# Two-layer trunk with gated mixer, rotary attention and SiLU-gated feed-forward

A Trainium2 kernel in Tile, and a series of changes to it. Each change is traced through the code, then its result is given.

The kernel carries 256 tokens as two blocks of 128 rows in `hres` through a gated mixer, an attention layer and a feed-forward block after each. The weights that `Weights` loads are fetched in fp32 by the sync queue and split into high and low fp16 parts on the scalar and vector engines, and each product with them is formed as three fp16 matmuls accumulated in PSUM. Activations are split in the same way, and those passed to `flip16` are transposed into place by DMA. `Pace` and `Chain` are build-time Python that decides where in the instruction streams each evacuation step is issued; the tile framework supplies the semaphores and slots. Residual sums are added from PSUM into `hres`, and the last feed-forward block stores them through `orow`.

## The inputs

The reference program's inputs, by name, type and shape:

~~~text
x: float32 [1, 256, 1024]
positions: int32 [1, 256]
norm_mix: float32 [2, 1024]
norm_ffn: float32 [2, 1024]
ffn_w_in: float32 [2, 1024, 5632]
ffn_w_out: float32 [2, 2816, 1024]
a_w_in: float32 [1, 1024, 3080]
a_b_gates: float32 [1, 8]
a_g_out: float32 [1, 4, 256]
a_w_out: float32 [1, 1024, 1024]
b_w_in: float32 [1, 1024, 3072]
b_g_q: float32 [1, 128]
b_g_k: float32 [1, 128]
b_w_out: float32 [1, 1024, 1024]
c_w_in: float32 [0, 1024, 6144]
c_g_out: float32 [0, 4, 512]
c_w_out: float32 [0, 2048, 1024]
d_w_in: float32 [0, 1024, 2048]
d_conv_w: float32 [0, 4, 1024]
d_conv_b: float32 [0, 1024]
d_w_gates: float32 [0, 4, 256, 512]
d_b_gates: float32 [0, 4, 512]
d_lru: float32 [0, 1024]
d_w_out: float32 [0, 1024, 1024]
~~~

## The kernel

This version passes the check below. Parts that the changes do not touch are left out, as marked.

~~~python
import heapq
import math
from contextlib import ExitStack
import numpy as np
import concourse.bass as bass
import concourse.tile as tile
from concourse import mybir
from concourse._compat import with_exitstack
F32 = mybir.dt.float32
F16 = mybir.dt.float16
BF16 = mybir.dt.bfloat16
I32 = mybir.dt.int32
AF = mybir.ActivationFunctionType
ALU = mybir.AluOpType
AX = mybir.AxisListType
PSUM = bass.MemoryType.PSUM
P = 128
D = 1024
KD = D // P
S = 256
NT = S // P
EPS = 1e-6
BIG = -1.0e30
WS = 2048.0
AS = 16.0
HS = 1.0 / 4.0
PS = AS * WS
A_H, A_DK, A_DV = 4, 128, 256
A_SQ, A_SV = A_H * A_DK, A_H * A_DV
B_H, B_DH = 8, 128
ROPE_HALF = 16
ROPE_THETA = 500000.0
D_FF = 2816
NFF = D_FF // P
PSC = 1024.0
PA = 16.0
KS = 16.0
A_SCALE = PA * A_DK ** -0.5 / (AS * AS)
DL = {"warm": 10, "warm2": 1, "headn": 1.87}
RAWBUFS, WBUFS = 5, 8
START = [
# ... lines 42 to 55 left out
class Pace:
    def __init__(self):
        self.now, self.jobs, self.n, self.busy, self.hook = 0.0, [], 0, False, None
        self.free = dict(ACT=0.0, DVE=0.0, POOL=0.0, DMA=0.0)
        self.input = self.end = 0.0
        self.chains, self.waiting = [], []
    def work(self, engine, us, lag=0.1):
        self.free[engine] = max(self.now, self.free[engine], self.input) + us
        self.end = self.free[engine] + lag
        if self.input:
            self.input = self.end
    def due(self, engine, us):
        return any(c.todo[0][0] == engine and c.ready < self.now + max(us, c.margin) for c in self.chains if c.todo)
    def when(self, test, fn):
        job = [0.0, 0, fn]
        self.waiting.append((test, job))
        return job
    def later(self, us, fn):
        job = [self.now + us, self.n, fn]
        self.n += 1
        heapq.heappush(self.jobs, job)
        return job
    def finish(self, job):
        if job[2] is not None:
            fn, job[2] = job[2], None
            busy, self.busy = self.busy, True
            fn()
            self.busy = busy
    def spend(self, us):
        self.now += us
        if self.busy:
            return
        if self.hook is not None:
            self.hook()
        for test, job in list(self.waiting):
            if job[2] is None or test():
                self.waiting.remove((test, job))
                self.finish(job)
        while self.jobs and self.jobs[0][0] <= self.now:
            self.finish(heapq.heappop(self.jobs))
class Chain:
    def __init__(self, pace, todo, lands=False, margin=-9.0):
        self.margin = margin
        self.pace, self.todo, self.lands, self.ready, self.then = pace, list(todo), lands, pace.end, None
        pace.chains.append(self)
        self.arm()
    def arm(self):
        self.job = self.pace.later(self.ready - 0.3 - self.pace.now, self.step)
    def step(self):
# ... lines 105 to 111 left out
        else:
            pace.chains.remove(self)
            if self.then is not None:
                self.then()
    def finish(self):
        while self.todo:
            self.pace.finish(self.job)
    def through(self):
        return not self.todo and self.pace.now >= self.ready
class Engine:
    COST = dict(ACT=(0.14, 1270.0), DVE=(0.1, 960.0), POOL=(0.15, 440.0))
    def __init__(self, engine, name, pace):
        self.engine, self.name, self.pace = engine, name, pace
    def __getattr__(self, op):
        fn = getattr(self.engine, op)
        if not callable(fn) or "dma" in op:
            return fn
        def run(*args, **kw):
            n = max(math.prod(x.shape[1:]) for x in list(args) + list(kw.values()) if hasattr(x, "shape"))
            a, b = self.COST[self.name]
            us = a + n / b + (0.1 if kw.get("accum_out") is not None else 0.0)
            if kw.get("op") == ALU.pow:
                us = 0.43 + 0.15 * n
            self.pace.work(self.name, us)
            return fn(*args, **kw)
        return run
class Counted:
    def __init__(self, nc, pace):
        self.nc, self.vector, self.scalar, self.gpsimd = (
            nc, Engine(nc.vector, "DVE", pace), Engine(nc.scalar, "ACT", pace), Engine(nc.gpsimd, "POOL", pace))
    def __getattr__(self, name):
        return getattr(self.nc, name)
def in_queue_order(tc):
    last = {}
    for i in list(tc.nc.cur_bb.bb.instructions):
        if i.engine in last:
            tc.add_manual_dep(i, last[i.engine].name,
                              mybir.DependencyInfo(mybir.DependencyClass.NoSync, mybir.DependencyReason.DATA),
                              reason="queue order")
        last[i.engine] = i
@with_exitstack
def trunk(ctx: ExitStack, tc: tile.TileContext, a: dict, out: bass.AP):
    pace = Pace()
    nc = Counted(tc.nc, pace)
    const = ctx.enter_context(tc.tile_pool(name="const", bufs=1))
    wpool = ctx.enter_context(tc.tile_pool(name="wpool", bufs=1))
    act = ctx.enter_context(tc.tile_pool(name="act", bufs=2))
    small = ctx.enter_context(tc.tile_pool(name="small", bufs=4))
    px = ctx.enter_context(tc.tile_pool(name="px", bufs=4, space=PSUM))
    py = ctx.enter_context(tc.tile_pool(name="py", bufs=4, space=PSUM))
    def xbank(name):
        return px.tile([P, 512], F32, tag="x", name=name)
    def ybank(name):
        return py.tile([P, 512], F32, tag="y", name=name)
    def mm(dst, lhsT, rhs, start, stop):
        nc.tensor.matmul(dst, lhsT, rhs, start=start, stop=stop)
    wa, wb = a["a_w_in"][0], a["b_w_in"][0]
    VCOL, OCOL, GCOL = 2 * A_SQ, 2 * A_SQ + A_SV, 2 * A_SQ + 2 * A_SV
    SB = B_H * B_DH
    def k4(raw):
        return raw.rearrange("p (k n) -> p k n", k=4)
    def in_rows(w, col, half):
        rows = w[half * 512:(half + 1) * 512, col:col + 512].rearrange("(k p) n -> p k n", p=P)
        return lambda raw: [(k4(raw)[:, k, :], rows[:, k, :]) for k in range(4)]
    def ffn_rows(w, f, half):
        src = [w[half * 512:(half + 1) * 512, g * D_FF + f * 256:g * D_FF + (f + 1) * 256].rearrange("(k p) n -> p k n", p=P)
               for g in range(2)]
        return lambda raw: [(k4(raw)[:, 2 * k:2 * k + 2, g * 256:(g + 1) * 256], src[g][:, 2 * k:2 * k + 2, :])
                            for k in range(2) for g in range(2)]
    def out_rows(w, i):
        rows = w[i * 256:(i + 1) * 256, :].rearrange("(k p) n -> p k n", p=P)
        return lambda raw: [(raw[:, (2 * k + n) * 512:(2 * k + n + 1) * 512], rows[:, k, n * 512:(n + 1) * 512])
                            for k in range(2) for n in range(2)]
# ... lines 185 to 192 left out
    class Weights:
        def __init__(self):
            self.raws, self.parts = [], []
            self.highs = self.lows = self.taken = self.freed = 0
            self.owed, self.landed, self.split = 0, {}, {}
            self.quarters = []
        def load(self, whole=True):
            i = len(self.raws)
            raw = wpool.tile([P, 2048], F32, tag="raw", bufs=RAWBUFS, name=f"raw{i}")
            self.raws.append(raw)
            self.quarters += [(i, view, src) for view, src in specs[i](raw)]
            while whole and self.quarters:
                self.quarter()
        def quarter(self):
            i, view, src = self.quarters.pop(0)
            nc.sync.dma_start(view, src)
            pace.work("DMA", 0.73)
            self.landed[i] = pace.end + 2.2
        def half(self, n):
            return slice(n % 2 * 1024, (n % 2 + 1) * 1024)
        def high(self):
            i, sl = self.highs // 2, self.half(self.highs)
            if i == len(self.parts):
                self.parts.append([wpool.tile([P, 2048], F16, tag=f"w{x}", bufs=WBUFS, name=f"w{x}{i}") for x in "hl"])
            nc.scalar.activation(self.parts[i][0][:, sl], self.raws[i][:, sl], AF.Copy, scale=WS)
            self.split[self.highs] = pace.end
            self.highs += 1
        def low(self):
            i, sl = self.lows // 2, self.half(self.lows)
            h, l = self.parts[i]
            nc.vector.scalar_tensor_tensor(l[:, sl], self.raws[i][:, sl], WS, h[:, sl], op0=ALU.mult, op1=ALU.subtract)
            self.lows += 1
            self.owed += 1 - self.lows % 2
        def load_owed(self, whole=False):
            if self.owed and len(self.raws) < len(specs):
                self.load(whole)
                self.owed -= 1
        def loaded(self, i):
            return i < len(self.raws) and not any(q[0] <= i for q in self.quarters) and self.landed.get(i, 0.0) < pace.now + 0.3
# ... lines 232 to 257 left out
        def take_k(self, n, k):
            ps = [(h.rearrange("p (k n) -> p k n", k=k), l.rearrange("p (k n) -> p k n", k=k)) for h, l in self.take(n)]
            return [(h[:, j, :], l[:, j, :]) for h, l in ps for j in range(k)]
        def free(self, n):
            self.freed += n
    ws = Weights()
    ident = const.tile([P, P], F32, name="ident")
# ... lines 265 to 267 left out
    rows_mix = const.tile([KD, P], F32, name="rows_mix")
    zero16 = act.tile([P, 1024], F16, tag="n16", bufs=2, name="zero16")[:, 0:512]
    nc.vector.memset(zero16, 0.0)
    zerob = const.tile([P, P], BF16, name="zerob")
    nc.gpsimd.memset(zerob, 0.0)
    mhalf = const.tile([P, 8], F32, name="mhalf")
    nc.vector.memset(mhalf, -0.5)
    hres = [const.tile([P, D], F32, name=f"x{t}") for t in range(NT)]
# ... lines 276 to 280 left out
    for half in range(2):
        raw = wpool.tile([P, 2048], F32, tag="raw", bufs=RAWBUFS, name=f"raw{half}")
# ... lines 283 to 291 left out
    def gain_cols(name, rows, n):
        b = ybank(name)
        nc.tensor.transpose(b[:, 0:n], rows[0:n, :], ident[0:n, 0:n])
        cols = const.tile([P, n], F32, name=f"cols_{name}")
        return b, cols
    def bcast_row(dst, src, n):
        nc.gpsimd.dma_start(dst, bass.AP(tensor=src.tensor, offset=src.offset, ap=[[0, P], [1, n]]))
    def new_u(name):
        both = act.tile([P, KD, 2, S], F16, tag="u16", bufs=1, name=f"u16_{name}")
        return both[:, :, 0, :], both[:, :, 1, :], both
    def square_half(t, n, ss):
        junk = act.tile([P, 512], F32, tag="junk", bufs=1, name="junk")
        nc.scalar.activation(junk, hres[t][:, n * 512:(n + 1) * 512], AF.Square, accum_out=ss[:, n:n + 1])
    def residual_half(t, n, bank, scale, ss=None):
        sl = slice(n * 512, (n + 1) * 512)
        def add():
            nc.vector.scalar_tensor_tensor(hres[t][:, sl], bank, scale, hres[t][:, sl], op0=ALU.mult, op1=ALU.add)
        if ss is None:
            add()
            return None
        pace.end = pace.now + 0.15
        return Chain(pace, [("DVE", add), ("ACT", lambda: square_half(t, n, ss))], True, 1.25)
    def new_ss(t):
        return small.tile([P, 2], F32, name="ss")
    def after(chain, fn):
        chain.heirs = []
        chain.then = lambda: chain.heirs.append(fn())
    def rms_factor(ss):
        s1 = small.tile([P, 1], F32, name="s1")
        nc.vector.tensor_scalar(s1, ss[:, 0:1], ss[:, 1:2], D * EPS, op0=ALU.add, op1=ALU.add)
        r = small.tile([P, 1], F32, name="r")
        pace.input = pace.end
        nc.gpsimd.tensor_tensor(r, s1, mhalf[:, 0:1], op=ALU.pow)
        pace.input, pace.free["DVE"] = 0.0, pace.free["POOL"]
        return r
    def gain_row(src):
        grow = act.tile([P, D], F32, tag="grow", bufs=1, name="grow")
        bcast_row(grow, src, D)
        return grow
    def norm(name, t, ss, grow, u, sums):
        un = act.tile([P, D], F32, tag="u", name=f"u_{name}{t}")
        c = math.sqrt(D) * AS
        r, halves = [], []
        def factor():
            sums[0].finish()
            r.append(rms_factor(ss))
            halves.extend(half(j) for j in range(2))
        def half(j):
            sl = slice(j * 512, (j + 1) * 512)
            v = un[:, sl].rearrange("p (k n) -> p k n", k=4)
            n16 = []
            def scale():
                nc.vector.scalar_tensor_tensor(un[:, sl], hres[t][:, sl], r[0], grow[:, sl], op0=ALU.mult, op1=ALU.mult)
            def parts():
                return (n16[0].rearrange("p (k x s) -> p k x s", k=4, x=2)[:, :, x, :] for x in range(2))
            def high():
                n16.append(new16())
                h, l = parts()
                nc.scalar.activation(h, v, AF.Copy, scale=c)
            def low():
                h, l = parts()
                nc.vector.scalar_tensor_tensor(l, v, c, h, op0=ALU.mult, op1=ALU.subtract)
                flip16(u[2][:, 4 * j:4 * j + 4, :, t * P:(t + 1) * P].rearrange("p k x s -> p (k x) s"), n16[0])
            return Chain(pace, [("DVE", scale), ("ACT", high), ("DVE", low)], True, 1.25)
        after(sums[1], lambda: Chain(pace, [("DVE", factor)], True, 1.25))
        def finish():
            for c in sums:
                c.finish()
            for c in sums[1].heirs:
                c.finish()
            for c in halves:
                c.finish()
        return finish
    def transpose4(pt, src):
        for i in range(4):
            nc.tensor.transpose(pt[:, i * P:(i + 1) * P], src[:, i * P:(i + 1) * P], ident)
        pace.spend(0.44)
    def split_cols(dh, dl, pt, gcols, k0, t, part):
        sl = slice(t * P, (t + 1) * P)
        for i in range(4):
            src, g, h = pt[:, i * P:(i + 1) * P], gcols[:, k0 + i:k0 + i + 1], dh[:, k0 + i, sl]
            if part == "uh":
                nc.scalar.activation(h, src, AF.Copy, scale=g)
            else:
                nc.vector.scalar_tensor_tensor(dl[:, k0 + i, sl], src, g, h, op0=ALU.mult, op1=ALU.subtract)
    def flip16(dst, src):
        nc.sync.dma_start(dst, src, transpose=True)
        pace.work("DMA", 1.9, 1.3)
    def new16():
        return act.tile([P, 1024], F16, tag="n16", bufs=2, name="n16")
    def parts16(dst, src, engine):
        nc.scalar.activation(dst[:, 0, :], src, AF.Copy)
        engine.tensor_tensor(dst[:, 1, :], src, dst[:, 0, :], op=ALU.subtract)
    def two_parts(dst, src, scale):
        nc.scalar.activation(dst[0], src, AF.Copy, scale=scale)
        nc.vector.scalar_tensor_tensor(dst[1], src, scale, dst[0], op0=ALU.mult, op1=ALU.subtract)
    def proj_tok(dst, u, w, t, ks=range(KD), steps=1):
        uh, ul, _ = u
        sl = slice(t * P, (t + 1) * P)
        n = dst.shape[-1]
        for k in ks:
            wh, wl = w[k]
            for i, (lhs, rhs) in enumerate(((uh, wh), (uh, wl), (ul, wh))):
                mm(dst, lhs[:, k, sl], rhs, k == 0 and i == 0, k == KD - 1 and i == 2)
                if i >= 3 - steps:
                    pace.spend(3 / steps * (n / 2400 + 0.0025))
    def acc_chunk(banks, yh, yl, w, t, first, last, ns=(0, 1)):
        wh, wl = w
        sl = slice(t * P, (t + 1) * P)
        for lhs, rhs, s0, s1 in ((yh, wh, first, False), (yh, wl, False, False), (yl, wh, False, last)):
            for n in ns:
                mm(banks[n], lhs[:, sl], rhs[:, n * 512:(n + 1) * 512], s0, s1)
                pace.spend(0.216)
    u = new_u("a")
    for half in range(2):
        h = wpool.tile([P, 2048], F16, tag="wh", bufs=WBUFS, name=f"wh{half}")
        l = wpool.tile([P, 2048], F16, tag="wl", bufs=WBUFS, name=f"wl{half}")
# ... lines 409 to 412 left out
    def split_chunk(k, op):
        raw = k4(ws.raws[k // 4])[:, k % 4, :]
        if op == "wh":
            nc.scalar.activation(w[k][0], raw, AF.Copy, scale=WS)
        else:
            nc.vector.scalar_tensor_tensor(w[k][1], raw, WS, w[k][0], op0=ALU.mult, op1=ALU.subtract)
    ss = [new_ss(t) for t in range(NT)]
    junk2 = act.tile([P, D], F32, tag="grow", bufs=1, name="junk2")[:, 0:512]
# ... lines 421 to 423 left out
    un = [act.tile([P, D], F32, tag="u", name=f"u_a{t}") for t in range(NT)]
# ... lines 425 to 467 left out
    pool_a = tc.tile_pool(name="pa", bufs=1)
    pa = pool_a.__enter__()
    gr = pa.tile([P, KD, 8], F32, name="gr")
    nc.gpsimd.dma_start(gr, wa[:, GCOL:].rearrange("(k p) n -> p k n", p=P))
    bgate = pa.tile([P, 8], F32, name="bgate")
    bcast_row(bgate, a["a_b_gates"][0], 8)
    triu = pa.tile([P, P], F32, name="triu")
    ones = pa.tile([P, P], F32, name="ones")
# ... lines 476 to 478 left out
    gout = pa.tile([P, A_SV], F32, name="gout")
    bcast_row(gout, a["a_g_out"][0], A_SV)
    neg_st = pa.tile([P, P], BF16, name="neg_st")
    nc.gpsimd.affine_select(out=neg_st, in_=zerob, pattern=[[1, P]], compare_op=ALU.is_ge, fill=BIG,
                            base=0, channel_multiplier=-1)
    neg_ts = const.tile([P, P], BF16, name="neg_ts")
    nc.gpsimd.affine_select(out=neg_ts, in_=zerob, pattern=[[-1, P]], compare_op=ALU.is_ge, fill=BIG,
                            base=0, channel_multiplier=1)
    identb = const.tile([P, P], BF16, name="identb")
    nc.gpsimd.tensor_copy(identb, ident)
    sel = pa.tile([96, A_H, P], BF16, name="sel")
    m3 = pa.tile([96, S], BF16, name="m3")
# ... lines 491 to 495 left out
    zrow = pa.tile([A_H, S], F32, name="zrow")
    nc.gpsimd.memset(zrow, 0.0)
    va = [pa.tile([P, NT, A_SV], F16, name=f"va{x}") for x in "hl"]
    ones16 = pa.tile([P, 1], F16, name="ones16")
    nc.gpsimd.memset(ones16, 1.0 / PA)
    posi = const.tile([P, NT], I32, name="posi")
    nc.gpsimd.dma_start(posi, a["positions"].rearrange("b (t p) -> p (b t)", p=P))
    gqk = const.tile([P, 2, B_DH], F32, name="gqk")
    bcast_row(gqk[:, 0, :], a["b_g_q"][0], B_DH)
    bcast_row(gqk[:, 1, :], a["b_g_k"][0], B_DH)
    def v_evac(i, t, b):
        two_parts([x[:, t, i * 512:(i + 1) * 512] for x in va], b, 1.0 / WS)
    for t in range(NT):
        v_evac(0, t, bv0[t])
    gh = pa.tile([P, KD, 8], F16, name="gh")
    gl = pa.tile([P, KD, 8], F16, name="gl")
    gate = pa.tile([P, NT, 8], F32, name="gate")
    def g4(name):
        return pa.tile([P, NT, A_H], F32, name=name)
    gi, gf = gate[:, :, 0:A_H], gate[:, :, A_H:8]
    fcum, acol, mcol, em = (g4(n) for n in ("fcum", "acol", "mcol", "em"))
    nabs, ex, w1, lnw, corr, rw, sp, lf = (g4(n) for n in ("nabs", "ex", "w1", "lnw", "corr", "rw", "sp", "lf"))
    m, r1 = (pa.tile([A_H, S], F32, name=n) for n in ("mrow", "mrest"))
    part = pa.tile([A_H, S], BF16, name="part")
    mtodo, mdone = [], {}
    def follows(name, made, chain=None, test=None):
        def run():
            mdone[name] = made()
        job = pace.when(lambda: (chain is None or chain() is not None and chain().through()) and (test is None or test()), run)
        mtodo.append((name, job, chain))
    def ensure(name):
        for n, job, chain in mtodo:
            if chain is not None and job[2] is not None:
                chain().finish()
            pace.finish(job)
            if n == name:
                break
    def small_chain(todo):
        pace.end = pace.now + 0.15
        return Chain(pace, todo, True, 1.25)
    def gates():
        bs = [ybank(f"gate{t}") for t in range(NT)]
        for t in range(NT):
            proj_tok(bs[t][:, 0:8], u, [(gh[:, k, :], gl[:, k, :]) for k in range(KD)], t)
        pace.spend(2.0)
        def first():
            for t in range(NT):
                nc.vector.scalar_tensor_tensor(gate[:, t, :], bs[t][:, :8], 1.0 / PS, bgate, op0=ALU.mult, op1=ALU.add)
            nc.vector.scalar_tensor_tensor(nabs, gf, -1.0, gf, op0=ALU.mult, op1=ALU.min)
        def log():
            nc.scalar.activation(lnw, w1, AF.Ln)
            pace.work("ACT", 1.28)
        def last():
            nc.vector.scalar_tensor_tensor(corr, w1, 1.0, ex, op0=ALU.subtract, op1=ALU.subtract)
            nc.vector.reciprocal(rw, w1)
            nc.vector.tensor_tensor(corr, corr, rw, op=ALU.mult)
            nc.vector.tensor_tensor(sp, lnw, corr, op=ALU.subtract)
            nc.vector.scalar_tensor_tensor(lf, gf, 0.0, sp, op0=ALU.min, op1=ALU.subtract)
        return small_chain([("DVE", first), ("ACT", lambda: nc.scalar.activation(ex, nabs, AF.Exp)),
                            ("DVE", lambda: nc.vector.tensor_scalar(w1, ex, 1.0, None, op0=ALU.add)),
                            ("ACT", log), ("DVE", last)])
    def cumsum():
        pf = ybank("pf")
        mm(pf[:, 0:A_H], triu, lf[:, 0, :], True, True)
        mm(pf[:, A_H:2 * A_H], ones, lf[:, 0, :], True, False)
        mm(pf[:, A_H:2 * A_H], triu, lf[:, 1, :], False, True)
        pace.spend(0.7)
        def columns():
            nc.vector.tensor_copy(fcum, pf[:, 0:2 * A_H].rearrange("p (t h) -> p t h", t=NT))
            nc.vector.tensor_tensor(acol, gi, fcum, op=ALU.subtract)
        return small_chain([("DVE", columns)])
# ... lines 567 to 571 left out
        def rows():
            nc.vector.tensor_tensor_scan(m, pr[0:A_H, 0:S], zrow, 0.0, ALU.max, ALU.max)
            nc.vector.tensor_copy(m3[0:A_H], m)
            nc.vector.tensor_tensor(r1, m, m3[0:A_H], op=ALU.subtract)
            nc.vector.tensor_copy(part, r1)
            nc.vector.tensor_copy(m3[32:32 + A_H], r1)
            nc.vector.tensor_tensor(m3[64:64 + A_H], r1, part, op=ALU.subtract)
# ... lines 579 to 587 left out
    wt = pa.tile([P, A_H, 384], F32, name="wt")
    def decay(h):
        b = ybank(f"arg{h}")
        mm(b[:, 0:256], sel[:, h, :], m3, True, False)
        mm(b[:, 0:128], identb, neg_st, False, True)
        mm(b[:, 256:384], sel[:, h, :], m3[:, P:], True, False)
        mm(b[:, 256:384], identb, neg_st, False, True)
        pace.spend(0.4)
        def exps():
            nc.scalar.activation(wt[:, h, 0:256], b[:, 0:256], AF.Exp, bias=acol[:, 0, h:h + 1])
            nc.scalar.activation(wt[:, h, 256:384], b[:, 256:384], AF.Exp, bias=acol[:, 1, h:h + 1])
        return small_chain([("ACT", exps)])
    aT = [pa.tile([P, 2 * A_H, S], F16, name=f"{n}T") for n in "qk"]
    qchains = {}
    def qk_done(g, t, b):
        n16 = new16()
        nc.scalar.activation(n16[:, 0:512], b, AF.Copy, scale=1.0 / WS)
        def low():
            nc.vector.scalar_tensor_tensor(n16[:, 512:1024], b, 1.0 / WS, n16[:, 0:512], op0=ALU.mult, op1=ALU.subtract)
            flip16(aT[g][:, :, t * P:(t + 1) * P], n16)
        qchains[g, t] = Chain(pace, [("DVE", low)], True)
    zg = pa.tile([P, NT, A_SV], F32, name="zg")
    def scores(h):
# ... lines 611 to 620 left out
        pt = pa.tile([P, 384], F32, tag="pt", bufs=2, name="pt")
        p16 = pa.tile([P, 2, 384], F16, tag="p16", bufs=2, name="p16")
# ... lines 623 to 629 left out
    def attend_a(h):
# ... lines 631 to 649 left out
        ssq, dm, rd, q1, cc = (small.tile([P, NT], F32, name=n) for n in ("ssq", "dm", "rd", "q1", "cc"))
        def squares():
            for t in range(NT):
                junk = act.tile([P, 512], F32, tag="junk", bufs=1, name="junk")
                nc.scalar.activation(junk[:, :A_DV], nb[:, t * A_DV:(t + 1) * A_DV], AF.Square, accum_out=ssq[:, t:t + 1])
        def divisor():
            nc.vector.scalar_tensor_tensor(dm, den[:, 0:NT], -1.0, em[:, :, h], op0=ALU.mult, op1=ALU.max)
            nc.vector.tensor_tensor(dm, den[:, 0:NT], dm, op=ALU.max)
            nc.vector.reciprocal(rd, dm)
        def factor():
            nc.gpsimd.tensor_tensor(q1, ssq, rd, op=ALU.mult)
            nc.gpsimd.tensor_tensor(q1, q1, rd, op=ALU.mult)
            nc.gpsimd.tensor_scalar(q1, q1, A_DV * EPS * (PA * AS) ** 2, None, op0=ALU.add)
            nc.gpsimd.tensor_tensor(q1, q1, mhalf[:, :NT], op=ALU.pow)
            nc.gpsimd.tensor_tensor(cc, q1, rd, op=ALU.mult)
        def scale():
            for t in range(NT):
                sl = slice(h * A_DV, (h + 1) * A_DV)
                nc.vector.scalar_tensor_tensor(zg[:, t, sl], nb[:, t * A_DV:(t + 1) * A_DV], cc[:, t:t + 1], gout[:, sl],
                                               op0=ALU.mult, op1=ALU.mult)
        zchains[h] = small_chain([("ACT", squares), ("DVE", divisor), ("POOL", factor), ("DVE", scale)])
    ajobs, sjobs, schains, zchains, p16s, latest = {}, {}, {}, {}, {}, [0.0]
    def have_z(i, finish=False):
        for h in (2 * i, 2 * i + 1):
            if finish:
                pace.finish(sjobs[h])
                pace.finish(ajobs[h])
                zchains[h].finish()
            elif h not in zchains or not zchains[h].through():
                return False
        return True
    for g in range(2):
        w = ws.take_k(2, 4)
        for t in range(NT):
            b = xbank(f"a{'qk'[g]}{t}")
            proj_tok(b, u, w, t)
            qk_done(g, t, b)
            if (g, t) == (0, 0):
                nc.vector.tensor_scalar(gh, gr, WS, None, op0=ALU.mult)
                nc.vector.scalar_tensor_tensor(gl, gr, WS, gh, op0=ALU.mult, op1=ALU.subtract)
            if (g, t) == (0, 1):
                prev = "gates"
                mdone["gates"] = gates()
                for name, made in [("cumsum", cumsum), ("cummax", cummax)] + [
                        (f"arg{h}", lambda h=h: decay(h)) for h in range(A_H)] + [("maxcol", maxcol)]:
                    follows(name, made, lambda prev=prev: mdone.get(prev))
                    prev = name
        ws.free(2)
    def scores_when(h):
        def test():
            return all(c.through() for c in qchains.values()) and f"arg{h}" in mdone and mdone[f"arg{h}"].through() \
                and pace.now >= latest[0] + DL["headn"]
        return test
    for h in range(2):
        sjobs[h] = pace.when(scores_when(h), lambda h=h: scores(h))
    w = ws.take_k(2, 4)
    for t in range(NT):
# ... lines 707 to 710 left out
    for h in range(2, A_H):
        sjobs[h] = pace.when(scores_when(h), lambda h=h: scores(h))
    yT = pa.tile([P, 2, KD, S], F16, name="yT")
    yjobs, ychains = {}, {}
    def y_part(i, t, b):
        sg = pa.tile([P, 512], F32, tag="sg", bufs=2, name=f"sg{i}{t}")
        nc.scalar.activation(sg, b, AF.Sigmoid, scale=1.0 / PS)
        def gated():
            nc.vector.scalar_tensor_tensor(sg, sg, math.sqrt(A_DV) * AS, zg[:, t, i * 512:(i + 1) * 512],
                                           op0=ALU.mult, op1=ALU.mult)
        y16 = []
        def high():
            y16.append(new16())
            nc.scalar.activation(y16[0][:, 0:512], sg, AF.Copy)
        def low():
            nc.vector.tensor_tensor(y16[0][:, 512:1024], sg, y16[0][:, 0:512], op=ALU.subtract)
            flip16(yT[:, i, :, t * P:(t + 1) * P], y16[0])
        def go():
            have_z(i, True)
            pace.end = pace.now
            ychains[i, t] = Chain(pace, [("DVE", gated), ("ACT", high), ("DVE", low)], True)
        ready = pace.end
        yjobs[i, t] = pace.when(lambda: have_z(i) and pace.now >= ready - 0.3, go)
    for i in range(2):
        w = ws.take_k(2, 4)
# ... lines 736 to 740 left out
    def out_proj(name, y, ready, u_next, grow):
        w = []
        banks = [[xbank(f"{name}o{t}{n}") for n in range(2)] for t in range(NT)]
        def part(t, ks, ns=(0, 1)):
            for k in ks:
                if len(w) <= k:
                    w.extend(ws.take_k(1, 2))
                ready(t, k)
                acc_chunk(banks[t], *y(k), w[k], t, k == 0, k == KD - 1, ns)
        half = KD // 2
        part(0, range(half))
        part(1, range(half), (0,))
        ss = new_ss(0)
        sums = []
        for n in range(2):
            part(0, range(half, KD), (n,))
            sums.append(residual_half(0, n, banks[0][n], 1.0 / PS, ss))
        j0 = norm(name, 0, ss, grow, u_next, sums)
        ss = new_ss(1)
        part(1, range(half, KD), (0,))
        part(1, range(0, 3), (1,))
        sums = [residual_half(1, 0, banks[1][0], 1.0 / PS, ss)]
        part(1, range(3, KD), (1,))
        sums.append(residual_half(1, 1, banks[1][1], 1.0 / PS, ss))
        j0()
        ws.free(4)
        return norm(name, 1, ss, grow, u_next, sums)
    def ready_a(t, k):
        pace.finish(yjobs[k // 4, t])
        ychains[k // 4, t].finish()
    grow = gain_row(a["norm_ffn"][0])
    u = new_u("f0")
    j1 = out_proj("a", lambda k: (yT[:, k // 4, k % 4], yT[:, k // 4, 4 + k % 4]), ready_a, u, grow)
    pool_a.__exit__(None, None, None)
    def ffn(l, u, j1, u_next, gain, middle):
        pool_f = tc.tile_pool(name=f"pf{l}", bufs=1)
        pfp = pool_f.__enter__()
        hT = pfp.tile([P, NFF // 2, 4, S], F16, name=f"h{l}")
        def hid(k):
            return hT[:, k // 2, k % 2], hT[:, k // 2, 2 + k % 2]
        def hidden(f, t, w):
            b = (xbank, ybank)[t](f"gu{l}{f}{t}")
            proj_tok(b, u, w, t, steps=3)
            sg = pfp.tile([P, 256], F32, tag="fsg", bufs=2, name=f"fsg{l}{f}{t}")
            nc.scalar.activation(sg, b[:, 0:256], AF.Silu, scale=1.0 / PS)
            hf = pfp.tile([P, 256], F32, tag="fh", bufs=4, name=f"fh{l}{f}{t}")
            h2 = []
            def prod():
                nc.vector.scalar_tensor_tensor(hf, b[:, 256:512], HS / PS, sg, op0=ALU.mult, op1=ALU.mult)
            def high():
                h2.append(new16()[:, 0:512])
                nc.scalar.activation(h2[0][:, 0:256], hf, AF.Copy)
            def low():
                nc.vector.tensor_tensor(h2[0][:, 256:512], hf, h2[0][:, 0:256], op=ALU.subtract)
                flip16(hT[:, f, :, t * P:(t + 1) * P], h2[0])
            hjobs[f, t] = Chain(pace, [("DVE", prod), ("ACT", high), ("DVE", low)])
        hjobs = {}
        w = []
        for t in range(NT):
            if t == 1:
                j1()
                grow = gain_row(gain) if gain is not None else None
            for f in range(2):
                if t == 0:
                    w.append(ws.take_k(2, 4))
                hidden(f, t, w[f])
                if t == 1:
                    ws.free(2)
        for f in range(2, NFF // 2):
            w = ws.take_k(2, 4)
            for t in range(NT):
                hidden(f, t, w)
            ws.free(2)
            if f == 2 and middle is not None:
                middle()
        banks = [[xbank(f"f{l}o{t}{n}") for n in range(2)] for t in range(NT)]
        npc, tail = NFF // 2, 4
        for i in range(npc - tail):
            w = ws.take_k(1, 2)
            for j in range(2):
                k = 2 * i + j
                for t in range(NT):
                    hjobs[k // 2, t].finish()
                    if t == 1 and u_next is None and k == NFF - 2 * tail - 1:
                        for n in range(2):
                            acc_chunk(banks[t], *hid(k), w[j], t, False, n == 1, (n,))
                    else:
                        acc_chunk(banks[t], *hid(k), w[j], t, k == 0, False)
            ws.free(1)
        w = []
        k0 = NFF - 2 * tail
        scale = 1.0 / (WS * HS)
        orow = out.rearrange("b s d -> (b s) d")
        job = None
        for t in range(NT):
            last_layer = u_next is None
            ss = None if last_layer else new_ss(t)
            sums = []
            for ns in ((0, 1),) if t == 0 else ((0,),) if last_layer else ((0,), (1,)):
                for j in range(2 * tail):
                    k = k0 + j
                    if len(w) <= j:
                        w += ws.take_k(1, 2)
                    hjobs[k // 2, t].finish()
                    acc_chunk(banks[t], *hid(k), w[j], t, False, k == NFF - 1, ns)
                for n in ns:
                    sums.append(residual_half(t, n, banks[t][n], scale, ss))
                    if last_layer:
                        sl = slice(n * 512, (n + 1) * 512)
                        nc.sync.dma_start(orow[t * P:(t + 1) * P, sl], hres[t][:, sl])
            if last_layer and t == 1:
                residual_half(1, 1, banks[1][1], scale)
                bs = [ybank(f"end{q}") for q in range(2)]
                for j in range(2 * tail):
                    (yh, yl), (wh, wl) = hid(k0 + j), w[j]
                    for q in range(2):
                        sl = slice(512 + q * 256, 768 + q * 256)
                        for i, (lhs, rhs) in enumerate(((yh, wh), (yh, wl), (yl, wh))):
                            mm(bs[q][:, 0:256], lhs[:, P:S], rhs[:, sl], j == 0 and i == 0, j == 2 * tail - 1 and i == 2)
                for q, queue in enumerate((nc.sync, nc.scalar)):
                    sl = slice(512 + q * 256, 768 + q * 256)
                    nc.vector.scalar_tensor_tensor(hres[1][:, sl], bs[q][:, 0:256], scale, hres[1][:, sl],
                                                   op0=ALU.mult, op1=ALU.add)
                    queue.dma_start(orow[P:S, sl], hres[1][:, sl])
            if not last_layer:
                if job is not None:
                    job()
                job = norm(f"f{l}", t, ss, grow, u_next, sums)
        ws.free(tail)
        pool_f.__exit__(None, None, None)
        return job
    ng = 2
    pos = const.tile([P, NT], F32, name="pos")
    inv = const.tile([P, ROPE_HALF], F32, name="inv")
    gq = const.tile([P, B_DH], F32, name="gq")
    tab = const.tile([P, ng, NT, 4, ROPE_HALF], F32, name="tab")
    def rope_tables():
# ... lines 878 to 882 left out
        ang = small.tile(shp, F32, name="ang")
# ... lines 884 to 889 left out
        for off, shift in ((0.0, 0.0), (0.25, math.pi / 2)):
            kk = small.tile(shp, F32, name=f"kk{len(res)}")
            nc.vector.tensor_scalar(kk, ang, 1.0 / (2 * math.pi), off, op0=ALU.mult, op1=ALU.add)
            nc.vector.tensor_scalar(kk, kk, magic, None, op0=ALU.add)
            nc.vector.tensor_scalar(kk, kk, magic, None, op0=ALU.subtract)
            rr = small.tile(shp, F32, name=f"rr{len(res)}")
            nc.vector.scalar_tensor_tensor(rr, kk, -c1, ang, op0=ALU.mult, op1=ALU.add)
            nc.vector.scalar_tensor_tensor(rr, kk, -c2, rr, op0=ALU.mult, op1=ALU.add)
            nc.vector.scalar_tensor_tensor(rr, kk, -c3, rr, op0=ALU.mult, op1=ALU.add)
            if shift:
                nc.vector.tensor_scalar(rr, rr, shift, None, op0=ALU.add)
            nc.vector.tensor_scalar(rr, rr, 3.1415925, -3.1415925, op0=ALU.min, op1=ALU.max)
            sn = small.tile(shp, F32, name=f"sn{len(res)}")
# ... lines 903 to 917 left out
    def middle():
        pace.later(1.0, rope_tables)
# ... lines 920 to 922 left out
    pool_b = tc.tile_pool(name="pb", bufs=1)
    pb = pool_b.__enter__()
    qkT = [pb.tile([P, 2, 8, S], F16, name=f"b{n}T") for n in "qk"]
    vb = [pb.tile([P, NT, D], F16, name=f"vb{x}") for x in "hl"]
    tjobs = {}
    def qk_norm(g, i, t, b):
        sq = act.tile([P, 512], F32, tag="junk", bufs=1, name="sq")
        ss = small.tile([P, 4], F32, name="ss4")
# ... lines 931 to 936 left out
        rs = small.tile([P, 4], F32, name="rs4")
        nc.gpsimd.tensor_tensor(rs, ss, mhalf[:, 0:4], op=ALU.pow)
        pace.input = 0.0
        qn = pb.tile([P, 4, B_DH], F32, tag="qn", bufs=3, name="qn")
        src = qn.rearrange("p h d -> p (h d)")
        n16 = []
        def scale():
            for h in range(4):
                bh = b[:, h * B_DH:(h + 1) * B_DH]
                if g == 0:
                    nc.vector.scalar_tensor_tensor(qn[:, h, :], bh, rs[:, h:h + 1], gq, op0=ALU.mult, op1=ALU.mult)
                else:
                    nc.scalar.activation(qn[:, h, :], bh, AF.Copy, scale=rs[:, h:h + 1])
        def rotate():
            H = ROPE_HALF
            t1 = pb.tile([P, 4, 2, 2 * H], F32, tag="t1", bufs=2, name="t1")
# ... lines 953 to 959 left out
        def high():
            n16.append(new16())
            nc.scalar.activation(n16[0][:, 0:512], src, AF.Copy)
        def low():
            nc.vector.tensor_tensor(n16[0][:, 512:1024], src, n16[0][:, 0:512], op=ALU.subtract)
            flip16(qkT[g][:, i, :, t * P:(t + 1) * P], n16[0])
        tjobs[g, i, t] = Chain(pace, [("DVE" if g == 0 else "ACT", scale), ("DVE", rotate), ("ACT", high), ("DVE", low)], True)
    vjobs, last = {}, [0.0]
    def parts_chain(dst, src, scale):
        nc.scalar.activation(dst[0], src, AF.Copy, scale=scale)
        return Chain(pace, [("DVE", lambda: nc.vector.scalar_tensor_tensor(dst[1], src, scale, dst[0],
                                                                           op0=ALU.mult, op1=ALU.subtract))])
    def v_done(i, t, b):
        vjobs[i, t] = parts_chain([x[:, t, i * 512:(i + 1) * 512] for x in vb], b, 1.0 / WS)
    pts = {}
    def softmax(h):
# ... lines 976 to 988 left out
        mx = small.tile([P, NT], F32, name="mx")
        p = pb.tile([P, 384], F32, tag="p", bufs=4, name="p")
        sm = small.tile([P, NT], F32, name="sm")
        rs = small.tile([P, NT], F32, name="rsm")
        p16 = pb.tile([P, 2, 384], F16, tag="p16", bufs=3, name="p16")
        cols = (slice(0, 128), slice(128, 384))
        def biggest():
            for t in range(NT):
                nc.vector.tensor_reduce(mx[:, t:t + 1], b[:, cols[t]], axis=AX.X, op=ALU.max, negate=True)
        def exps():
            for t in range(NT):
                nc.scalar.activation(p[:, cols[t]], b[:, cols[t]], AF.Exp, bias=mx[:, t:t + 1], accum_out=sm[:, t:t + 1])
        def factor():
            nc.vector.tensor_scalar(sm, sm, 1.0 / PSC, None, op0=ALU.mult)
            nc.vector.reciprocal(rs, sm)
        def high():
            for t in range(NT):
                nc.scalar.activation(p16[:, 0, cols[t]], p[:, cols[t]], AF.Copy, scale=rs[:, t:t + 1])
        def low():
            for t in range(NT):
                nc.vector.scalar_tensor_tensor(p16[:, 1, cols[t]], p[:, cols[t]], rs[:, t:t + 1], p16[:, 0, cols[t]],
                                               op0=ALU.mult, op1=ALU.subtract)
            pT = pb.tile([P, 2, 3, P], F16, tag="pT", bufs=6, name=f"pT{h}")
            flip16(pT.rearrange("p x c s -> p (x c) s"), p16.rearrange("p x n -> p (x n)"))
            pts[h] = [pT[:, x].rearrange("p c s -> p (c s)") for x in range(2)]
# ... lines 1014 to 1017 left out
    oh = pb.tile([P, KD, S], F16, name="oh")
    ol = pb.tile([P, KD, S], F16, name="ol")
# ... lines 1020 to 1034 left out
    def scores_when(h):
        chains = [tjobs[g, h // 4, t] for g in range(2) for t in range(NT)]
        return lambda: all(c.through() for c in chains) and pace.now >= last[0] + 1.7
    def outputs_when(hp):
        def test():
            return all(2 * hp + j in fjobs and fjobs[2 * hp + j].through() for j in range(2)) \
                and all((hp // 2, t) in vjobs and vjobs[hp // 2, t].through() for t in range(NT))
        return test
# ... lines 1043 to 1066 left out
    def ready_b(t, k):
        pace.finish(ojobs[k // 2])
        parts[k // 2].finish()
# ... lines 1070 to 1075 left out
_INS = ["x", "positions", "norm_mix", "norm_ffn", "ffn_w_in", "ffn_w_out", "a_w_in", "a_b_gates", "a_g_out",
        "a_w_out", "b_w_in", "b_g_q", "b_g_k", "b_w_out"]
def kernel(**inputs):
# ... lines 1079 to 1082 left out
    for name in _INS:
        x = np.ascontiguousarray(inputs[name])
        arrays[f"in_{name}"] = x
        args[name] = nc.dram_tensor(f"in_{name}", x.shape, mybir.dt.from_np(x.dtype), kind="ExternalInput").ap()
    out = nc.dram_tensor("out_0", (1, S, D), F32, kind="ExternalOutput").ap()
# ... lines 1088 to 1092 left out
~~~

## The check

Each version is built for the chip and then run in the instruction-level simulator with its race detector on. The run must end, and the outputs must be finite and agree with the reference within bounds. A version can fail by a data race (a PSUM bank conflict among them), a semaphore race, a deadlock, NaN or inf, wrong values, a read of memory that it has not written, or a refusal by the build. The simulator fills memory that was never written with NaN and refuses most reads of bytes that still belong to an earlier tile. Tile gives a tile its slot at its first write; tiles of one tag take their slots in the order in which the code first writes them, while other ready work may be reordered; a deadlock over slots is found when the kernel is built.

## Change 1, to the kernel above

~~~diff
--- before.py
+++ after.py
@@ -328,14 +328,29 @@
         grow = act.tile([P, D], F32, tag="grow", bufs=1, name="grow")
         bcast_row(grow, src, D)
         return grow
-    def norm(name, t, ss, grow, u, sums):
+    def norm(name, t, ss, grow, u, sums, soon=False):
         un = act.tile([P, D], F32, tag="u", name=f"u_{name}{t}")
         c = math.sqrt(D) * AS
         r, halves = [], []
         def factor():
             sums[0].finish()
             r.append(rms_factor(ss))
-            halves.extend(half(j) for j in range(2))
+            halves.extend(half_soon() if soon and j == 0 else half(j) for j in range(2))
+        def half_soon():
+            flips = []
+            first = Chain(pace, [("DVE", lambda: nc.vector.scalar_tensor_tensor(
+                un[:, 0:512], hres[t][:, 0:512], r[0], grow[:, 0:512], op0=ALU.mult, op1=ALU.mult))], True, 1.25)
+            def flip():
+                first.finish()
+                pt = ybank(f"ut_{name}{t}")
+                transpose4(pt, un)
+                src = pt.rearrange("p (k s) -> p k s", k=4)
+                h, l = (x[:, 0:4, t * P:(t + 1) * P] for x in u[0:2])
+                pace.end = pace.now + 0.15
+                flips.append(Chain(pace, [
+                    ("ACT", lambda: nc.scalar.activation(h, src, AF.Copy, scale=c)),
+                    ("DVE", lambda: nc.vector.scalar_tensor_tensor(l, src, c, h, op0=ALU.mult, op1=ALU.subtract))], True, 1.25))
+            return pace.when(first.through, flip), flips
         def half(j):
             sl = slice(j * 512, (j + 1) * 512)
             v = un[:, sl].rearrange("p (k n) -> p k n", k=4)
@@ -360,7 +375,11 @@
             for c in sums[1].heirs:
                 c.finish()
             for c in halves:
-                c.finish()
+                if isinstance(c, tuple):
+                    pace.finish(c[0])
+                    c[1][0].finish()
+                else:
+                    c.finish()
         return finish
     def transpose4(pt, src):
         for i in range(4):
@@ -757,11 +776,10 @@
             sums.append(residual_half(0, n, banks[0][n], 1.0 / PS, ss))
         j0 = norm(name, 0, ss, grow, u_next, sums)
         ss = new_ss(1)
-        part(1, range(half, KD), (0,))
-        part(1, range(0, 3), (1,))
-        sums = [residual_half(1, 0, banks[1][0], 1.0 / PS, ss)]
-        part(1, range(3, KD), (1,))
-        sums.append(residual_half(1, 1, banks[1][1], 1.0 / PS, ss))
+        sums = []
+        for n in range(2):
+            part(1, range(half if n == 0 else 0, KD), (n,))
+            sums.append(residual_half(1, n, banks[1][n], 1.0 / PS, ss))
         j0()
         ws.free(4)
         return norm(name, 1, ss, grow, u_next, sums)
@@ -821,11 +839,7 @@
                 k = 2 * i + j
                 for t in range(NT):
                     hjobs[k // 2, t].finish()
-                    if t == 1 and u_next is None and k == NFF - 2 * tail - 1:
-                        for n in range(2):
-                            acc_chunk(banks[t], *hid(k), w[j], t, False, n == 1, (n,))
-                    else:
-                        acc_chunk(banks[t], *hid(k), w[j], t, k == 0, False)
+                    acc_chunk(banks[t], *hid(k), w[j], t, k == 0, False)
             ws.free(1)
         w = []
         k0 = NFF - 2 * tail
@@ -836,7 +850,7 @@
             last_layer = u_next is None
             ss = None if last_layer else new_ss(t)
             sums = []
-            for ns in ((0, 1),) if t == 0 else ((0,),) if last_layer else ((0,), (1,)):
+            for ns in ((0, 1),) if t == 0 else ((0,), (1,)):
                 for j in range(2 * tail):
                     k = k0 + j
                     if len(w) <= j:
@@ -848,20 +862,6 @@
                     if last_layer:
                         sl = slice(n * 512, (n + 1) * 512)
                         nc.sync.dma_start(orow[t * P:(t + 1) * P, sl], hres[t][:, sl])
-            if last_layer and t == 1:
-                residual_half(1, 1, banks[1][1], scale)
-                bs = [ybank(f"end{q}") for q in range(2)]
-                for j in range(2 * tail):
-                    (yh, yl), (wh, wl) = hid(k0 + j), w[j]
-                    for q in range(2):
-                        sl = slice(512 + q * 256, 768 + q * 256)
-                        for i, (lhs, rhs) in enumerate(((yh, wh), (yh, wl), (yl, wh))):
-                            mm(bs[q][:, 0:256], lhs[:, P:S], rhs[:, sl], j == 0 and i == 0, j == 2 * tail - 1 and i == 2)
-                for q, queue in enumerate((nc.sync, nc.scalar)):
-                    sl = slice(512 + q * 256, 768 + q * 256)
-                    nc.vector.scalar_tensor_tensor(hres[1][:, sl], bs[q][:, 0:256], scale, hres[1][:, sl],
-                                                   op0=ALU.mult, op1=ALU.add)
-                    queue.dma_start(orow[P:S, sl], hres[1][:, sl])
             if not last_layer:
                 if job is not None:
                     job()
~~~

The change adds an optional `half_soon` path to `norm`, reorders `out_proj`'s second-block parts into a loop over `n`, and finishes the last layer's second block entirely in `banks[1]`, without the `end` banks. Two things are to be checked: whether `banks[1][1]` receives every chunk once between one start and one stop before `residual_half` reads it, and whether `finish` handles every entry `factor` puts in `halves`.

In `out_proj`, `part(1, range(half), (0,))` has already put chunks 0 to 3 into `banks[1][0]`. The new loop gives that bank chunks 4 to 7 and gives `banks[1][1]` chunks 0 to 7: 24 matmuls, the first with start and the last with stop. In the last `ffn`, both banks of `t` = 1 take chunks 0 to 13, then `((0,), (1,))` sends 14 to 21 to each: 66 matmuls, start at `k == 0`, stop at `k == NFF - 1`. Each `[P, 512]` F32 tile is a whole bank, so by the Trainium skill's PSUM page one group's start clears no other group's bits. `residual_half` follows the bank's last `part` in `out_proj` and the complete `j` loop in `ffn`, and the tracked dependency makes its read wait. Each chunk counts once, and the `dma_start` in the loop over `ns` stores both halves of `hres[1]` to `orow`.

The printed calls of `norm` pass six arguments, so `soon` is False and `half_soon() if soon and j == 0 else half(j)` yields two `Chain` objects. `finish` completes `sums` and then the heirs, whose `factor` fills `halves`, before it loops over `halves`. Both entries take the `else` branch and are issued.

Verdict: it passes the check.

Result: the version passed the check.

## Change 2, on top of change 1

This one passes the check and is taken as given; later changes start from it.

~~~diff
--- before.py
+++ after.py
@@ -328,29 +328,14 @@
         grow = act.tile([P, D], F32, tag="grow", bufs=1, name="grow")
         bcast_row(grow, src, D)
         return grow
-    def norm(name, t, ss, grow, u, sums, soon=False):
+    def norm(name, t, ss, grow, u, sums):
         un = act.tile([P, D], F32, tag="u", name=f"u_{name}{t}")
         c = math.sqrt(D) * AS
         r, halves = [], []
         def factor():
             sums[0].finish()
             r.append(rms_factor(ss))
-            halves.extend(half_soon() if soon and j == 0 else half(j) for j in range(2))
-        def half_soon():
-            flips = []
-            first = Chain(pace, [("DVE", lambda: nc.vector.scalar_tensor_tensor(
-                un[:, 0:512], hres[t][:, 0:512], r[0], grow[:, 0:512], op0=ALU.mult, op1=ALU.mult))], True, 1.25)
-            def flip():
-                first.finish()
-                pt = ybank(f"ut_{name}{t}")
-                transpose4(pt, un)
-                src = pt.rearrange("p (k s) -> p k s", k=4)
-                h, l = (x[:, 0:4, t * P:(t + 1) * P] for x in u[0:2])
-                pace.end = pace.now + 0.15
-                flips.append(Chain(pace, [
-                    ("ACT", lambda: nc.scalar.activation(h, src, AF.Copy, scale=c)),
-                    ("DVE", lambda: nc.vector.scalar_tensor_tensor(l, src, c, h, op0=ALU.mult, op1=ALU.subtract))], True, 1.25))
-            return pace.when(first.through, flip), flips
+            halves.extend(half(j) for j in range(2))
         def half(j):
             sl = slice(j * 512, (j + 1) * 512)
             v = un[:, sl].rearrange("p (k n) -> p k n", k=4)
@@ -375,11 +360,7 @@
             for c in sums[1].heirs:
                 c.finish()
             for c in halves:
-                if isinstance(c, tuple):
-                    pace.finish(c[0])
-                    c[1][0].finish()
-                else:
-                    c.finish()
+                c.finish()
         return finish
     def transpose4(pt, src):
         for i in range(4):
~~~

## Change 3, on top of change 2

~~~diff
--- before.py
+++ after.py
@@ -757,10 +757,11 @@
             sums.append(residual_half(0, n, banks[0][n], 1.0 / PS, ss))
         j0 = norm(name, 0, ss, grow, u_next, sums)
         ss = new_ss(1)
-        sums = []
-        for n in range(2):
-            part(1, range(half if n == 0 else 0, KD), (n,))
-            sums.append(residual_half(1, n, banks[1][n], 1.0 / PS, ss))
+        part(1, range(half, KD), (0,))
+        part(1, range(0, 3), (1,))
+        sums = [residual_half(1, 0, banks[1][0], 1.0 / PS, ss)]
+        part(1, range(3, KD), (1,))
+        sums.append(residual_half(1, 1, banks[1][1], 1.0 / PS, ss))
         j0()
         ws.free(4)
         return norm(name, 1, ss, grow, u_next, sums)
@@ -831,18 +832,30 @@
             last_layer = u_next is None
             ss = None if last_layer else new_ss(t)
             sums = []
-            for ns in ((0, 1),) if t == 0 else ((0,), (1,)):
+            for ns in ((0, 1),) if t == 0 else ((0,),) if last_layer else ((0,), (1,)):
                 for j in range(2 * tail):
                     k = k0 + j
                     if len(w) <= j:
                         w += ws.take_k(1, 2)
                     hjobs[k // 2, t].finish()
+                    if last_layer and ns == (1,) and k == NFF - 1:
+                        break
                     acc_chunk(banks[t], *hid(k), w[j], t, False, k == NFF - 1, ns)
-                for n in ns:
-                    sums.append(residual_half(t, n, banks[t][n], scale, ss))
-                    if last_layer:
-                        sl = slice(n * 512, (n + 1) * 512)
-                        nc.sync.dma_start(orow[t * P:(t + 1) * P, sl], hres[t][:, sl])
+                else:
+                    for n in ns:
+                        sums.append(residual_half(t, n, banks[t][n], scale, ss))
+                        if last_layer:
+                            sl = slice(n * 512, (n + 1) * 512)
+                            nc.sync.dma_start(orow[t * P:(t + 1) * P, sl], hres[t][:, sl])
+                    continue
+                (yh, yl), (wh, wl) = hid(k), w[j]
+                for q, queue in ((2, nc.sync), (3, nc.scalar)):
+                    sl, bs = slice(q * 256, (q + 1) * 256), slice(q * 256 - 512, q * 256 - 256)
+                    for i, (lhs, rhs) in enumerate(((yh, wh), (yh, wl), (yl, wh))):
+                        mm(banks[t][1][:, bs], lhs[:, P:S], rhs[:, sl], False, i == 2)
+                    nc.vector.scalar_tensor_tensor(hres[t][:, sl], banks[t][1][:, bs], scale, hres[t][:, sl],
+                                                   op0=ALU.mult, op1=ALU.add)
+                    queue.dma_start(orow[t * P:(t + 1) * P, sl], hres[t][:, sl])
             if not last_layer:
                 if job is not None:
                     job()
~~~

The change splits `out_proj`'s second-block parts around a residual and, in `ffn`, adds a last-layer path meant to finish chunk `NFF - 1` in two 256-column pieces. Two things are to be checked: whether columns 512 to 1023 of `hres[1]` get their full sum and reach `orow`, and whether matmuls into one piece of `banks[t][1]` keep partial sums intact while the other is read.

In the last layer at `t` = 1, `((0, 1),) if t == 0 else ((0,),) if last_layer else ((0,), (1,))` gives the single entry `(0,)`. The new test, `last_layer and ns == (1,) and k == NFF - 1`, needs an entry that this layer never has. The `j` loop therefore ends without `break`. Its `else` adds and stores columns 0 to 511, and `continue` leaves no further `ns`. `banks[1][1]` stops at chunks 0 to 13, 42 matmuls, and nothing later in `ffn` reads it. Columns 512 to 1023 of `hres[1]` receive nothing from this last feed-forward block, and no store of them to `orow[P:S, 512:1024]` is issued.

The piecewise matmuls pass start as `False`, so by the Trainium skill's PSUM page they would clear no written bits. They stand after the `else`, reachable only through `break`, and are never issued. The split in `out_proj` still gives `banks[1][1]` chunks 0 to 2 and then 3 to 7.

A block of 128 rows by 512 columns of the output stays unwritten, which the simulator holds as NaN.

Verdict: it produces NaN or inf.

Result: the version produced NaN or inf.

~~~text
output 0 (1, 256, 1024): relative error nan (under 2e-2 is asked for); farthest at (0, 128, 512): nan for -13.283417701721191; 65536 of 262144 elements are not finite
~~~

## Change 4, on top of change 2

~~~diff
--- before.py
+++ after.py
@@ -843,6 +843,20 @@
                     if last_layer:
                         sl = slice(n * 512, (n + 1) * 512)
                         nc.sync.dma_start(orow[t * P:(t + 1) * P, sl], hres[t][:, sl])
+            if last_layer and t == 1:
+                residual_half(1, 1, banks[1][1], scale)
+                bs = [ybank(f"end{q}") for q in range(2)]
+                for j in range(2 * tail):
+                    (yh, yl), (wh, wl) = hid(k0 + j), w[j]
+                    for q in range(2):
+                        sl = slice(512 + q * 256, 768 + q * 256)
+                        for i, (lhs, rhs) in enumerate(((yh, wh), (yh, wl), (yl, wh))):
+                            mm(bs[q][:, 0:256], lhs[:, P:S], rhs[:, sl], j == 0 and i == 0, j == 2 * tail - 1 and i == 2)
+                for q, queue in enumerate((nc.sync, nc.scalar)):
+                    sl = slice(512 + q * 256, 768 + q * 256)
+                    nc.vector.scalar_tensor_tensor(hres[1][:, sl], bs[q][:, 0:256], scale, hres[1][:, sl],
+                                                   op0=ALU.mult, op1=ALU.add)
+                    queue.dma_start(orow[P:S, sl], hres[1][:, sl])
             if not last_layer:
                 if job is not None:
                     job()
~~~

The change adds a last-layer block for `t == 1` that calls `residual_half` on `banks[1][1]`, computes the tail chunks into two `end` banks, adds them to `hres[1]` and stores both pieces. Two things are to be checked: whether each product enters `hres[1][:, 512:]` exactly once, and whether the store that lands last in `orow[P:S, 512:]` carries the final sum.

For `t` = 1 the loop over `((0,), (1,))` already sends chunks 14 to 21 to `banks[1][1]`, after chunks 0 to 13 from the earlier loop. Call the scaled sum of all 22 chunks F and that of the last eight T. `residual_half(t, n, banks[t][n], scale, ss)` makes `hres[1][:, 512:]` equal x + F, and the `dma_start` after it stores that. The new block then calls `residual_half(1, 1, banks[1][1], scale)` on the same full bank, giving x + 2F, and adds the two `end` banks, giving x + 2F + T. Chunks 0 to 13 enter twice and chunks 14 to 21 three times.

The first store reads `hres[1]`, which the second addition overwrites, so the tracked write-after-read dependency makes that addition wait for the store's completion. The Trainium skill's DMA page says the full semaphore increment means that the data has landed. The two piece stores read `hres[1]` after the later additions, so they land last in `orow[P:S, 512:]` and replace x + F with x + 2F + T.

Verdict: it gives wrong values.

Result: the version gave wrong values.

~~~text
output 0 (1, 256, 1024): relative error 4.864e-01 (under 2e-2 is asked for); farthest at (0, 200, 907): -86.54125213623047 for -35.06564712524414
~~~
